# A change to a kernel

A Trainium2 kernel in Tile for eight cores. Each change is traced through the code before it is run; then its result is given, and at the end why.

## The reference

~~~python
import jax, jax.numpy as jnp
from jax import lax
import numpy as np
D_MODEL = 2048
BATCH = 1
SEQ = 256
DEPTH = 2
W_CONV = D_MODEL // 2
HEAD_DIM = 64
N_Q_HEADS = (D_MODEL // 2) // HEAD_DIM
N_KV_HEADS = N_Q_HEADS // 4
GQA_GROUP = N_Q_HEADS // N_KV_HEADS
W_ATT = N_Q_HEADS * HEAD_DIM
W_KV = N_KV_HEADS * HEAD_DIM
W_MIX = W_CONV + W_ATT
IN_SPLITS = [W_CONV, W_CONV, W_CONV, W_ATT, W_KV, W_KV, W_ATT]
W_IN = sum(IN_SPLITS)
CONV_WIDTH = 31
CONV_PAD = CONV_WIDTH // 2
WINDOW = 128
BLK = 128
NUM_BUCKETS = 32
MAX_DISTANCE = 128
PLE_DIM = 256
EPS = 1e-6
NEG = -1e30
kernel_name = "hybrid_conv_swa_parallel_encoder"
def _rmsnorm(x, g):
    xf = x.astype(jnp.float32)
    y = xf * lax.rsqrt(jnp.mean(xf * xf, axis=-1, keepdims=True) + EPS)
    return (y * g.astype(jnp.float32)).astype(x.dtype)
def _layernorm(x, g, b):
    xf = x.astype(jnp.float32)
    mu = jnp.mean(xf, axis=-1, keepdims=True)
    xc = xf - mu
    y = xc * lax.rsqrt(jnp.mean(xc * xc, axis=-1, keepdims=True) + EPS)
    return (y * g.astype(jnp.float32) + b.astype(jnp.float32)).astype(x.dtype)
def _t5_band_buckets():
    q_off = np.arange(BLK)[:, None]
    k_off = np.arange(3 * BLK)[None, :] - BLK
    rel = k_off - q_off
    half = NUM_BUCKETS // 2
    ret = (rel > 0).astype(np.int32) * half
    n = np.abs(rel)
    max_exact = half // 2
    large = max_exact + (np.log(np.maximum(n, 1) / max_exact)
                         / np.log(MAX_DISTANCE / max_exact)
                         * (half - max_exact)).astype(np.int32)
    large = np.minimum(large, half - 1)
    ret = ret + np.where(n < max_exact, n, large)
    return ret.astype(np.int32), (n <= WINDOW)
def _band_bias(rel_bias):
    buckets, band = _t5_band_buckets()
    bias = jnp.take(rel_bias.astype(jnp.float32), jnp.asarray(buckets), axis=0)
    bias = jnp.transpose(bias, (2, 0, 1))
    bias = jnp.where(jnp.asarray(band)[None], bias, NEG)
    return bias.reshape(N_KV_HEADS, GQA_GROUP, BLK, 3 * BLK)
def _window_attention(q, k, v, bias_band, sink):
    B, S = q.shape[0], q.shape[1]
    nb = S // BLK
    scale = HEAD_DIM ** -0.5
    k_pad = jnp.pad(k, ((0, 0), (BLK, BLK), (0, 0), (0, 0)))
    v_pad = jnp.pad(v, ((0, 0), (BLK, BLK), (0, 0), (0, 0)))
    sink_f = sink.astype(jnp.float32).reshape(N_KV_HEADS, GQA_GROUP, 1)
    key_off = jnp.arange(3 * BLK) - BLK
    def one_block(b):
        start = b * BLK
        qb = lax.dynamic_slice_in_dim(q, start, BLK, axis=1)
        kb = lax.dynamic_slice_in_dim(k_pad, start, 3 * BLK, axis=1)
        vb = lax.dynamic_slice_in_dim(v_pad, start, 3 * BLK, axis=1)
        s = jnp.einsum('bqkgd,bskd->bkgqs', qb, kb,
                       preferred_element_type=jnp.float32) * scale + bias_band
        kpos = start + key_off
        valid = (kpos >= 0) & (kpos < S)
        s = jnp.where(valid, s, NEG)
        m = jnp.maximum(jnp.max(s, axis=-1), sink_f)
        e = jnp.exp(s - m[..., None])
        denom = jnp.sum(e, axis=-1) + jnp.exp(sink_f - m)
        pr = (e / denom[..., None]).astype(vb.dtype)
        return jnp.einsum('bkgqs,bskd->bqkgd', pr, vb)
    out = lax.map(one_block, jnp.arange(nb))
    return jnp.moveaxis(out, 0, 1).reshape(B, S, W_ATT)
def _conformer_conv(a_val, a_glu, conv_w, conv_b, cln_g, cln_b):
    a = a_val * jax.nn.sigmoid(a_glu)
    y = lax.conv_general_dilated(
        a, conv_w[:, None, :].astype(a.dtype), window_strides=(1,),
        padding=[(CONV_PAD, CONV_PAD)], dimension_numbers=('NWC', 'WIO', 'NWC'),
        feature_group_count=W_CONV) + conv_b
    y = _layernorm(y, cln_g, cln_b)
    return jax.nn.silu(y)
def setup_float32(seed: int = 0) -> dict:
    key = jax.random.key(0)
    ks = jax.random.split(key, 16)
    f32 = jnp.float32
    nrm = lambda k, shp, s: (jax.random.normal(k, shp, f32) * s)
    return {
        "x": nrm(ks[0], (BATCH, SEQ, D_MODEL), 1.0),
        "p": nrm(ks[1], (DEPTH, BATCH, SEQ, PLE_DIM), 1.0),
        "norm_g": 1.0 + nrm(ks[2], (DEPTH, D_MODEL), 0.02),
        "w_in": nrm(ks[3], (DEPTH, D_MODEL, W_IN), D_MODEL ** -0.5),
        "conv_w": nrm(ks[4], (DEPTH, CONV_WIDTH, W_CONV), CONV_WIDTH ** -0.5),
        "conv_b": nrm(ks[5], (DEPTH, W_CONV), 0.02),
        "cln_g": 1.0 + nrm(ks[6], (DEPTH, W_CONV), 0.02),
        "cln_b": nrm(ks[7], (DEPTH, W_CONV), 0.02),
        "sink": nrm(ks[8], (DEPTH, N_Q_HEADS), 0.5),
        "rel_bias": nrm(ks[9], (NUM_BUCKETS, N_Q_HEADS), 0.5),
        "w_out": nrm(ks[10], (DEPTH, W_MIX, D_MODEL), W_MIX ** -0.5),
        "w_pe": nrm(ks[11], (DEPTH, PLE_DIM, D_MODEL), PLE_DIM ** -0.5),
        "pe_g": 1.0 + nrm(ks[12], (DEPTH, D_MODEL), 0.02),
        "w_pg": nrm(ks[13], (DEPTH, D_MODEL, D_MODEL), D_MODEL ** -0.5),
        "final_g": 1.0 + nrm(ks[14], (D_MODEL,), 0.02),
    }
def reference_float32(x, p, norm_g, w_in, conv_w, conv_b, cln_g, cln_b, sink, rel_bias,
              w_out, w_pe, pe_g, w_pg, final_g):
    B, S, _ = x.shape
    bias_band = _band_bias(rel_bias)
    offs = np.cumsum(IN_SPLITS)[:-1].tolist()
    h = x
    for i in range(DEPTH):
        hn = _rmsnorm(h, norm_g[i])
        u = hn @ w_in[i]
        a_val, a_glu, a_z, q, k, v, b_z = jnp.split(u, offs, axis=-1)
        ya = _conformer_conv(a_val, a_glu, conv_w[i], conv_b[i], cln_g[i], cln_b[i])
        ya = ya * jax.nn.silu(a_z)
        q = q.reshape(B, S, N_KV_HEADS, GQA_GROUP, HEAD_DIM)
        k = k.reshape(B, S, N_KV_HEADS, HEAD_DIM)
        v = v.reshape(B, S, N_KV_HEADS, HEAD_DIM)
        yb = _window_attention(q, k, v, bias_band, sink[i]) * jax.nn.silu(b_z)
        h = h + jnp.concatenate([ya, yb], axis=-1) @ w_out[i]
        e = _rmsnorm(p[i] @ w_pe[i], pe_g[i])
        h = h + e * jax.nn.sigmoid(h @ w_pg[i])
    return _rmsnorm(h, final_g)
_drawn_inputs = setup_float32
def setup_float32(seed=0):
    import zlib
    import numpy as np
    out = dict(_drawn_inputs(seed))
    spreads = {}
    factors = {'norm_g': 6.237,
     'conv_b': 4.911,
     'cln_g': 8.0,
     'cln_b': 8.0,
     'sink': 8.0,
     'pe_g': 23.48,
     'final_g': 7.728}
    for name, (base, spread) in spreads.items():
        noise = np.random.default_rng([zlib.crc32(name.encode()), seed]).standard_normal(out[name].shape)
        drawn = base * np.exp(spread * noise) if base else spread * noise
        out[name] = __import__('jax').numpy.asarray(drawn.astype(out[name].dtype))
    for name, factor in factors.items():
        out[name] = (out[name] * factor).astype(out[name].dtype)
    return out
def setup_inputs():
    return {k: jnp.asarray(v).astype(jnp.bfloat16) for k, v in setup_float32(0).items()}
def reference(**inputs):
    out = reference_float32(**{k: v.astype(jnp.float32) for k, v in inputs.items()})
    return jax.tree.map(lambda v: v.astype(jnp.bfloat16), out)
~~~

## The kernel

This version passes the check below. Parts that the changes do not touch are left out, as marked.

~~~python
import numpy as np
import concourse.bass as bass
from concourse import mybir
from concourse.replica_groups import get_hbm_peer
BF = mybir.dt.bfloat16
F32 = mybir.dt.float32
FH = mybir.dt.float16
ALU = mybir.AluOpType
ACT = mybir.ActivationFunctionType
AX = mybir.AxisListType
ENG = mybir.EngineType
EPS = 1e-6
TAPS = (24, 22)
NEG = -1e30
SEG_OFF = {"val": 0, "glu": 1024, "z": 2048, "q": 3072, "k": 4096, "v": 4352, "bz": 4608}
SLOT = {"glu": 0, "val": 256, "q": 512, "bz": 768, "z": 1024, "k": 1280, "v": 1344}
def input_shard_spec():
    return {}
def _bucket_table():
    rel = np.arange(512) - 255
    half, max_exact = 16, 8
    ret = (rel > 0).astype(np.int32) * half
# ... lines 23 to 32 left out
def kernel(tc, ins, outs):
    with tc.manual_schedule(engines={ENG.PE, ENG.DVE, ENG.Activation, ENG.SP, ENG.Pool}):
        _kernel(tc, ins, outs)
def _kernel(tc, ins, outs):
    nc = tc.nc
    sp = nc.sync
    V, A, P, T = nc.vector, nc.scalar, nc.gpsimd, nc.tensor
    out = outs[0]
    x, p = ins["x"], ins["p"]
    with tc.sbuf_pool(name="sb", bufs=1) as sb, tc.psum_pool(name="ps", bufs=8) as pp, \
            tc.tile_pool(name="dr", bufs=1, space=bass.MemoryType.DRAM) as dr:
        def ps(shape=(128, 512), dtype=F32):
            return pp.tile(list(shape), dtype, name="ps", tag="ps")
        def new(nm, shape, dt=F32, tag=None):
            return sb.tile(list(shape), dt, name=nm, tag=tag or nm)
        pt = new("pt", [128, 4, 256], BF)
        rng = new("rng", [16, 128], BF)
        A.dma_start(out=rng[:], in_=ins["norm_g"][0].rearrange("(k c) -> k c", c=128))
        pid = sp.partition_id()
        par, pair = pid % 2, pid // 2
        acore = A.partition_id()
        aeven = acore % 2
        apar = (1 - aeven) * 256
        xh = new("xh", [128, 2, 1024], BF)
        xsr = new("xsr", [128, 2])
        sp.dma_start(out=xh[:, 0, :], in_=x[0, 0:128, bass.ds(par * 1024, 1024)])
        A.dma_start(out=xh[:, 1, :], in_=x[0, 128:256, bass.ds(aeven * 1024, 1024)])
        L2 = range(2)
        xr1 = [[new(f"xr1_{l}{i}", [128, 256], FH) for i in L2] for l in L2]
        xr2 = [new(f"xr2_{l}", [128, 2, 256], F32) for l in L2]
        xr3 = [new(f"xr3_{l}", [128, 256], FH) for l in L2]
        xr4 = [new(f"xr4_{l}", [128, 256], FH) for l in L2]
        mixA = [[new(f"mixA{l}{t}", [128, 8, 128], FH) for t in L2] for l in L2]
        mixB = [[new(f"mixB{l}{t}", [128, 8, 128], FH) for t in L2] for l in L2]
        hma = [[[new(f"hma{l}{t}{j}", [128, 8, 128], FH) for j in L2] for t in L2] for l in L2]
        he = [new(f"he{t}", [128, 8, 128], FH) for t in L2]
        fin = [[new(f"fin{t}{c}", [128, 8, 128], FH) for c in L2] for t in L2]
        fst = [new(f"fst{t}", [128, 8, 2]) for t in L2]
        hst = new("hst", [128, 8, 2])
        est_all = new("est_all", [128, 8, 4])
        lst_all = [new(f"lsta{l}", [128, 8, 4]) for l in L2]
        shared = [t[:] for t in [xsr] + xr1[0] + xr1[1] + xr2 + xr3 + xr4 + mixB[0] + mixB[1] + mixA[0] + mixA[1] + hma[0][0] + hma[0][1] + hma[1][0] + hma[1][1] + he
                  + fin[0] + fin[1] + fst + [hst, est_all] + lst_all]
        wz = new("wz", [128, 512], BF)
        V.memset(wz[:], 0.0)
        warm = new("warm", [128, 1])
        A.activation(out=warm[:], in_=wz[:, 0:1], func=ACT.Tanh)
        idf = new("idf", [128, 128])
        V.memset(idf[:], 0.0)
        P.affine_select(out=idf[:], in_=idf[:], compare_op=ALU.not_equal, fill=1.0, base=0,
                        pattern=[[-1, 128]], channel_multiplier=1)
        idb = new("idb", [128, 128], BF)
        V.tensor_copy(out=idb[:], in_=idf[:])
        wp = ps()
        for _ in range(9):
            T.matmul(wp[:], lhsT=wz[:, 0:128], rhs=wz[:], start=True, stop=True)
        vpar = V.partition_id() % 2
        chain = []
        def load(out_, in_, depth=None):
            d = sp.dma_start(out=out_, in_=in_)
            if depth and len(chain) >= depth:
                tc.add_manual_dep(d.ins, chain[-depth].ins.name,
                                  mybir.DependencyInfo(mybir.DependencyClass.Sync, mybir.DependencyReason.DATA),
                                  reason="bound the loads queued ahead of an exchange")
            chain.append(d)
        win = [new(f"win{l}", [128, 8, 1408], BF, tag=f"win{l}") for l in L2]
        def load_win(l, seg, parts=1, depth=None, only=None):
            w = 64 if seg in "kv" else 256
            src = ins["w_in"][l].rearrange("(k p) c -> p k c", p=128)
            cs = bass.ds(pair * w + SEG_OFF[seg], w)
            n = 8 // parts
            for i in range(parts) if only is None else [only]:
                if l == 0:
                    s_ = src[:, bass.ds(par * 8 + i * n, n), cs]
                else:
                    s_ = ins["w_in"][l].rearrange("(r j p) c -> p r j c", p=128, j=2)[:, i * n:(i + 1) * n, bass.ds(par, 1), cs]
                    s_ = s_.rearrange("p r j c -> p (r j) c")
                load(win[l][:, i * n:(i + 1) * n, SLOT[seg]:SLOT[seg] + w], s_, depth)
        rcw = new("rcw", [62, 128], BF)
        rows = new("rows", [128, 128], BF)
        V.memset(rows[:], 0.0)
        rb = new("rb", [33, 2], BF)
        V.memset(rb[:], 1.0)
        bt = new("btab", [33, 512], BF)
        bt_d = nc.inline_tensor(_bucket_table(), name="bucket_tab")
        sink = new("sink", [128, 4], BF)
        cs128, cs2 = bass.ds(pid * 128, 128), bass.ds(pid * 2, 2)
        sp.dma_start(out=rcw[:], in_=ins["conv_w"][:, :, cs128].rearrange("l k c -> (l k) c"))
        sp.dma_start(out=rb[0:32, :], in_=ins["rel_bias"][:, cs2])
        P.dma_start(out=bt[:], in_=bt_d[:])
        load_win(0, "glu", 2)
        load_win(0, "val")
        load_win(0, "k")
        load_win(0, "v")
        ppid = P.partition_id()
        pcs128, pcs2 = bass.ds(ppid * 128, 128), bass.ds(ppid * 2, 2)
        for i, nm in enumerate(("conv_b", "cln_g", "cln_b")):
            P.dma_start(out=rows[2 * i:2 * i + 2, :], in_=ins[nm][:, pcs128])
        P.dma_start(out=rows[6:8, :], in_=ins["pe_g"][0].rearrange("(k c) -> k c", c=128)[pcs2, :])
# ... lines 132 to 135 left out
        pegr, fgr = new("pegr", [128, 256], BF), new("fgr", [128, 256], BF)
        cs256 = bass.ds(pid * 256, 256)
        xo = new("xo", [128, 2, 256], BF)
        idh = new("idh", [128, 128], FH)
        V.tensor_copy(out=idh[:], in_=idf[:])
        idb2 = new("idb2", [128, 128], BF)
        V.tensor_scalar(out=idb2[:], in0=idf[:], scalar1=0.5, scalar2=None, op0=ALU.mult)
        onesb = new("onesb", [128, 1], BF)
        V.memset(onesb[:], 1.0)
# ... lines 145 to 152 left out
        V.tensor_copy(out=selK[:, 64:128], in_=idb[:, 0:64])
        V.tensor_copy(out=selV[:], in_=idb[:, 64:128])
        with tc.collective(replica_groups=[list(range(8))], shared_outs=shared, sems=39) as cc:
            sems = list(cc.sems)
            def gather(dst, src, repeat="R p f -> S p R f", rearrange=None):
                s = sems.pop(0)
                inc = cc.remote_dma_broadcast_einops(dst[:], src, remote_sem=s, repeat=repeat if not rearrange else None,
                                                     rearrange=rearrange)
                cc.wait_inc(s, inc, acquire=[dst[:]])
            def swap(dst, src):
                s = sems.pop(0)
                for arm in tc.SwitchCoreId([ENG.Pool], n=128):
                    peer = get_hbm_peer(arm.pa)
                    cc.remote_dma(dst[:], src[:], remote_sem=s, pid=peer.peer_pid, routing_id=peer.peer_routing_id,
                                  dma_engine_mask=peer.peer_dma_mask)
                cc.wait_inc(s, 16, acquire=[dst[:]])
            def rsqrt_cols(nm, ssum, n, scale):
                tmp = new(nm + "_t", [128, n])
                V.tensor_scalar(out=tmp[:], in0=ssum, scalar1=scale, scalar2=EPS, op0=ALU.mult, op1=ALU.add)
                dst = new(nm, [128, n])
                P.tensor_tensor(out=dst[:], in0=tmp[:], in1=mhalf[:, 0:n], op=ALU.pow)
                return dst
            def rowcast(bc, src, ident):
                for i in range(src.shape[1]):
                    T.matmul(bc[:, 128 * i:128 * i + 128], lhsT=src[:, i:i + 1].broadcast_to([128, 128]), rhs=ident[:],
                             start=True, stop=True)
            def split2(nm, src, between=None):
                hi, lo = new(nm + "_hi", [128, 2], BF), new(nm + "_lo", [128, 2], BF)
                V.tensor_copy(out=hi[:], in_=src)
                if between:
                    between()
                V.tensor_tensor(out=lo[:], in0=src, in1=hi[:], op=ALU.subtract)
                return hi, lo
            def rowcast2(bc, terms):
                for i in L2:
                    for term in terms:
                        T.matmul(bc[:, 128 * i:128 * i + 128], lhsT=term[:, i:i + 1].broadcast_to([128, 128]), rhs=idb2[:],
                                 start=term is terms[0], stop=term is terms[1])
            def fill(dst, n):
                for _ in range(n):
                    T.matmul(dst[:], lhsT=wz[:, 0:128], rhs=wz[:, 0:dst.shape[1]], start=True, stop=True)
# ... lines 194 to 199 left out
            def x_stat(t):
                junk = new(f"junk{t}", [128, 1024], BF, tag="junk")
                return A.activation(out=junk[:], in_=xh[:, t, :], func=ACT.Square, accum_out=xss[:, t:t + 1])
# ... lines 203 to 215 left out
            def load_ccw():
                tp = ps((128, 64), BF)
                T.transpose(tp[:, 0:62], rcw[:], idb[0:62, 0:62])
                V.tensor_copy(out=ccw[:], in_=tp[:, 0:62])
                V.tensor_copy(out=ccwf[:], in_=tp[:, 0:62])
            def build_diag(l):
                d = new(f"diag{l}", [128, 31, 128], BF, tag="diag")
                diag.append(d)
                if l == 1:
                    act_taps(1, 0, 15)
                    return
                for a, b in ((0, 8), (8, 16), (16, 24)):
                    diag_taps(0, a, b)
            def act_taps(l, a, b):
                for k in range(a, b):
                    A.activation(out=diag[l][:, k, :], in_=idb[:], func=ACT.Copy, scale=ccwf[:, 31 * l + k:31 * l + k + 1])
            def diag_taps(l, a, b):
                V.tensor_tensor(out=diag[l][:, a:b, :], in0=idb[:].unsqueeze(1).broadcast_to([128, b - a, 128]),
                                in1=ccw[:, 31 * l + a:31 * l + b].unsqueeze(2).broadcast_to([128, b - a, 128]), op=ALU.mult)
# ... lines 235 to 237 left out
            def load_cols():
                tp = ps((128, 128), BF)
                T.transpose(tp[:], rows[:], idb[:])
                V.tensor_copy(out=cols[:], in_=tp[:, 0:16])
# ... lines 242 to 246 left out
            def side_bias():
                for hh in L2:
                    tp = ps()
                    T.matmul(tp[:], lhsT=rb[:, hh:hh + 1].broadcast_to([33, 128]), rhs=bt[:], start=True, stop=True)
                    ts = new(f"ts{hh}", [128, 512], BF)
                    A.copy(out=ts[:], in_=tp[:])
                    td = dr.tile([128, 512], BF, name=f"td{hh}")
                    tds.append((td, ts))
            def side_store(g):
                gated(lambda: [load(td[:], ts[:]) for td, ts in tds], g)
            def side_read():
                for hh in L2:
                    tt = new(f"toep{hh}", [128, 384], BF)
                    d = tds[hh][0][:]
                    sp.dma_start(out=tt[:], in_=bass.AP(tensor=d.tensor, offset=d.offset + 127, ap=[[511, 128], [1, 384]]))
                    toep.append(tt)
            def load_e():
                load(pt[:], p.rearrange("l b (t p) c -> p (l b t) c", p=128))
                load(wpe[:], ins["w_pe"].rearrange("l (k p) c -> p (l k) c", p=128)[:, :, bass.ds(pid * 256, 256)])
            def load_wo(l_, ks):
                load_sq(wout[l_], ins["w_out"][l_], ks)
            def load_wg(l_, ks):
                load_sq(wpg[l_], ins["w_pg"][l_], ks)
            def load_xo():
                load(xo[:], x[0].rearrange("(t p) c -> p t c", p=128)[:, :, bass.ds(pid * 256, 256)])
            def load_tail():
                sp.dma_start(out=pegr[:], in_=ins["pe_g"][1:2, cs256].broadcast_to([128, 256]))
                sp.dma_start(out=fgr[:], in_=ins["final_g"][cs256].unsqueeze(0).broadcast_to([128, 256]))
            wout = [new("wo0", [128, 16, 256], BF)]
            wpg = [new("wg0", [128, 16, 256], BF)]
            def load_sq(dst, src, order, depth=3):
                for k in order:
                    load(dst[:, k:k + 4, :],
                         src.rearrange("(k p) c -> p k c", p=128)[:, k:k + 4, bass.ds(pid * 256, 256)], depth)
            def gated(fn, inst):
                n = len(chain)
                fn()
                tc.add_manual_dep(chain[n].ins, inst.ins.name,
                                  mybir.DependencyInfo(mybir.DependencyClass.Sync, mybir.DependencyReason.DATA),
                                  reason="keep the DMA queues free for exchanges")
            eT = new("eT", [128, 4, 256], F32)
            pT = new("pT", [128, 4, 256], BF, tag="junk")
            eh = new("eh", [128, 4, 256], F32, tag="hT")
            re = new("re", [128, 4])
            esq = new("esq", [128, 4, 256], BF)
            def load_h():
                tp = ps((128, 512), BF)
                for j in L2:
                    for t in L2:
                        T.transpose(tp[:, 256 * j + 128 * t:256 * j + 128 * t + 128], xo[:, t, 128 * j:128 * j + 128], idb[:])
                A.copy(out=h[:].rearrange("p j c -> p (j c)"), in_=tp[:])
            def e_tr(tp, a, b):
                for i in range(a, b):
                    for t in L2:
                        T.transpose(tp[:, 256 * i + 128 * t:256 * i + 128 * t + 128],
                                    pt[:, 2 * (i // 2) + t, 128 * (i % 2):128 * (i % 2) + 128], idb[:])
            est = new("est", [128, 4])
            def e_mm():
                ep = [ps(), ps()]
                for j in L2:
                    for k in L2:
                        T.matmul(ep[0][:, 256 * j:256 * j + 256], lhsT=wpe[:, k, 128 * j:128 * j + 128],
                                 rhs=pT[:, k, :], start=k == 0, stop=k == 1)
                for t in L2:
                    for k in L2:
                        T.matmul(ep[1][:, 256 * t:256 * t + 256], lhsT=pT[:, 2 + k, 128 * t:128 * t + 128],
                                 rhs=wpe[:, 2 + k, :], start=k == 0, stop=k == 1)
                return ep
            def e_out(ep):
                v3 = [e_[:].rearrange("p (j c) -> p j c", j=2) for e_ in ep]
                A.activation(out=esq[:, 0:2, :], in_=v3[0], func=ACT.Square)
                for t in L2:
                    A.activation(out=esq[:, 2 + t, :], in_=ep[1][:, 256 * t:256 * t + 256], func=ACT.Square,
                                 accum_out=est[:, 2 + t:3 + t])
            def e_copy(ep):
                for i, e_ in enumerate(ep):
                    V.tensor_copy(out=eT[:, 2 * i:2 * i + 2, :], in_=e_[:].rearrange("p (j c) -> p j c", j=2))
            def e_stat(estp):
                for t in L2:
                    for j in L2:
                        T.matmul(estp[:, t:t + 1], lhsT=esq[:, j, 128 * t:128 * t + 128],
                                 rhs=onesb[:], start=j == 0, stop=j == 1)
            def e_send(estp):
                g = V.tensor_copy(out=est[:, 0:2], in_=estp)
                gather(est_all, est[:])
                gated(lambda: load_wg(0, (12,)), g)
            def e_rstd(c):
                ess, est_ = new(f"ess{c}", [128, 2]), new(f"est_{c}", [128, 2])
                o = slice(2 * c, 2 * c + 2)
                V.tensor_reduce(out=ess[:], in_=est_all[:, :, o].rearrange("p r f -> p f r"), axis=AX.X, op=ALU.add)
                V.tensor_scalar(out=est_[:], in0=ess[:], scalar1=1.0 / 2048, scalar2=EPS, op0=ALU.mult, op1=ALU.add)
                P.tensor_tensor(out=re[:, o], in0=est_[:], in1=mhalf[:, 0:2], op=ALU.pow)
            pegh = new("pegh", [128, 256])
            def e_scale0(ebc):
                for j in L2:
                    V.scalar_tensor_tensor(out=eh[:, j, :], in0=eT[:, j, :], scalar=cols[:, 6 + j:7 + j],
                                           in1=ebc[:], op0=ALU.mult, op1=ALU.mult)
            def e_scale1():
                V.tensor_scalar(out=pegh[:], in0=pegr[:], scalar1=0.5, scalar2=None, op0=ALU.mult)
                for t in L2:
                    V.scalar_tensor_tensor(out=eh[:, 2 + t, :], in0=eT[:, 2 + t, :], scalar=re[:, 2 + t:3 + t],
                                           in1=pegh[:], op0=ALU.mult, op1=ALU.mult)
            rx = None
            for l in L2:
                def rhs(k, t):
                    if l == 0:
                        return hT[:, k, :]
                    return he[t][:, k, :]
                TS = [None] if l == 0 else [0, 1]
                def part(acc, base, o, t):
                    dst = acc[:, base:base + 256] if t is None else acc[:, base + 128 * t:base + 128 * t + 128]
                    for k in range(8):
                        T.matmul(dst, lhsT=win[l][:, k, o:o + 128], rhs=rhs(k, t), start=k == 0, stop=k == 7)
                def pair_part(acc, s):
                    for t in TS:
                        for c in L2:
                            part(acc, 256 * c, SLOT[s] + 128 * c, t)
                def own(acc):
                    return acc[:, bass.ds(vpar * 256, 256)]
                def theirs(acc):
                    return acc[:, bass.ds(apar, 256)]
                def tile_(nm, dt=F32, w=256, tag=None):
                    return new(nm + str(l), [128, w], dt, tag=tag or nm)
                def msum(nm, acc, recv):
                    s_ = tile_(nm + "m")
                    V.tensor_tensor(out=s_[:], in0=acc, in1=recv, op=ALU.add)
                    return s_
                def mscale(nm, s_, dt=F32, scale=None):
                    o = tile_(nm, dt)
                    if scale is None:
                        V.tensor_tensor(out=o[:], in0=s_[:], in1=rh[:], op=ALU.mult)
                    else:
                        V.scalar_tensor_tensor(out=o[:], in0=s_[:], scalar=scale, in1=rh[:], op0=ALU.mult, op1=ALU.mult)
                    return o
                gl, vl = ps(), ps()
                st1 = [new(f"st1{l}{i}", [128, 256], FH, tag=f"st1{i}") for i in L2]
                st2 = new(f"st2{l}", [128, 2, 256], F32, tag="st2")
                rh = tile_("rh")
                def half_rstd():
                    rbc = ps((128, 256))
                    rowcast2(rbc, split2(f"rx{l}", rx[:, 0:2]))
                    A.copy(out=rh[:], in_=rbc[:])
                if l == 0:
                    side_bias()
                    gated(lambda: load_win(0, "q", 2, None, 0), gate_x)
                    swap(xsr, xss)
                    for k in range(8):
                        for c in L2:
                            T.matmul(gl[:, 256 * c:256 * c + 256], lhsT=win[0][:, k, SLOT["glu"] + 128 * c:SLOT["glu"] + 128 * c + 128],
                                     rhs=hT[:, k, :], start=k + c == 0, stop=k + c == 8)
                    g = A.copy(out=st1[0][:], in_=theirs(gl))
                    swap(xr1[l][0], st1[0])
                    gated(lambda: load_win(0, "q", 2, None, 1), g)
                    act_taps(0, 27, 31)
                    pair_part(vl, "val")
                    xs2 = new("xs2", [128, 2])
                    V.tensor_tensor(out=xs2[:], in0=xss[:], in1=xsr[:], op=ALU.add)
                    rx = rsqrt_cols("rx", xs2[:], 2, 1.0 / 2048)
                    g = A.copy(out=st1[1][:], in_=theirs(vl))
# ... lines 406 to 409 left out
                    kv, qq_ = ps((128, 256)), ps()
                    part(kv, 0, SLOT["k"], None)
                    half_rstd()
                    A.copy(out=st2[:, 0, :], in_=kv[:])
                    for k in range(8):
                        for c in L2:
                            T.matmul(qq_[:, 256 * c:256 * c + 256], lhsT=win[0][:, k, SLOT["q"] + 128 * c:SLOT["q"] + 128 * c + 128],
                                     rhs=hT[:, k, :], start=k + c == 0, stop=k + c == 8)
                else:
                    def by_k(acc, s_, t, ks):
                        for k in ks:
                            for c in L2:
                                o = SLOT[s_] + 128 * c
                                T.matmul(acc[:, 256 * c + 128 * t:256 * c + 128 * t + 128], lhsT=win[1][:, k, o:o + 128],
                                         rhs=he[t][:, k, :], start=k + c + t == 0, stop=k + c + t == 9)
                    by_k(gl, "glu", 0, range(4))
# ... lines 426 to 430 left out
                    hss = new("hss", [128, 2])
                    V.tensor_reduce(out=hss[:], in_=hst[:].rearrange("p r f -> p f r"), axis=AX.X, op=ALU.add)
                    rx = rsqrt_cols("rx1", hss[:], 2, 1.0 / 2048)
                    diag_taps(1, 23, 31)
                    by_k(gl, "glu", 1, range(8))
                    g = A.copy(out=st1[0][:], in_=theirs(gl))
                    swap(xr1[l][0], st1[0])
                    gated(lambda: load_win(1, "q", 2, 3, 1), g)
                    by_k(vl, "val", 1, range(8))
                    g = A.copy(out=st1[1][:], in_=theirs(vl))
# ... lines 441 to 473 left out
                def conv(t, a, b):
                    for k in range(a, b):
                        T.matmul(cps[t][:], lhsT=diag[l][:, k, :],
                                 rhs=apad[:, k + 128 * t:k + 128 * t + 128], start=k == 0, stop=k == 30 and t == 0)
                acc, acc16 = tile_("acc", F32, 128), tile_("acc16", FH, 128)
                def taps(a, b):
                    for k in range(a, b):
                        src, w = apad[:, k + 128:k + 256], ccwf[:, 31 * l + k:31 * l + k + 1]
                        if k == TAPS[l]:
                            V.tensor_scalar(out=acc[:], in0=src, scalar1=w, scalar2=None, op0=ALU.mult)
                        else:
                            V.scalar_tensor_tensor(out=(acc16 if k == 30 else acc)[:], in0=src, scalar=w, in1=acc[:],
                                                   op0=ALU.mult, op1=ALU.add)
                y16, ysq = tile_("y16", FH), tile_("ysq", BF)
                lp = ps((128, 16))
                def y_stats(t):
                    o = slice(128 * t, 128 * t + 128)
                    A.activation(out=y16[:, o], in_=cps[t][:], func=ACT.Identity, bias=cb)
                    A.activation(out=ysq[:, o], in_=cps[t][:], func=ACT.Square, bias=cb)
                def y_mm(t):
                    o = slice(128 * t, 128 * t + 128)
                    T.matmul(lp[:, t:t + 1], lhsT=y16[:, o], rhs=onesk[:], start=True, stop=True)
                    T.matmul(lp[:, 2 + t:3 + t], lhsT=ysq[:, o], rhs=onesk[:], start=True, stop=True)
# ... lines 497 to 516 left out
                conv(1, 12, TAPS[l])
                T.matmul(cps[1][:], lhsT=idh[:], rhs=acc16[:], start=False, stop=True)
                y_stats(1)
                sc = [ps(), ps()]
                def scores(hh):
                    for qq in L2:
                        o = sc[hh][:, 256 * qq:256 * qq + 256]
                        T.matmul(o, lhsT=qb_[64 * hh:64 * hh + 64, 128 * qq:128 * qq + 128],
                                 rhs=(kz if hh else kvb)[64 * hh:64 * hh + 64, :], start=True, stop=True)
                e = new(f"e{l}", [128, 4, 256], FH, tag="e")
                den, nm, es = tile_("den", F32, 4), tile_("nm", F32, 4), tile_("es", F32, 4)
                mx, ns = tile_("mx", F32, 4), tile_("ns", F32, 4)
                sb_ = new(f"sb{l}", [128, 4, 256], F32, tag="scb")
                def rowmax(hh, between=None):
                    for qq in L2:
                        i = 2 * hh + qq
                        V.tensor_tensor_reduce(out=sb_[:, i, :], in0=sc[hh][:, 256 * qq:256 * qq + 256],
                                               in1=toep[hh][:, 128 * (1 - qq):128 * (1 - qq) + 256], scale=1.0,
                                               scalar=sinkf[:, 2 * l + hh:2 * l + hh + 1], op0=ALU.add, op1=ALU.max,
                                               accum_out=mx[:, i:i + 1])
                    if between:
                        between()
                    V.tensor_scalar(out=nm[:, 2 * hh:2 * hh + 2], in0=mx[:, 2 * hh:2 * hh + 2], scalar1=-1.0, scalar2=None,
                                    op0=ALU.mult)
                    V.tensor_scalar(out=ns[:, 2 * hh:2 * hh + 2], in0=mx[:, 2 * hh:2 * hh + 2], scalar1=-1.0,
                                    scalar2=sinkf[:, 2 * l + hh:2 * l + hh + 1], op0=ALU.mult, op1=ALU.add)
                def exps(hh):
                    for qq in L2:
                        i = 2 * hh + qq
                        A.activation(out=e[:, i, :], in_=sb_[:, i, :], func=ACT.Exp,
                                     bias=nm[:, i:i + 1], accum_out=den[:, i:i + 1])
                    if hh:
                        A.activation(out=es[:], in_=ns[:], func=ACT.Exp)
                def send_half(nm_, acc, dst):
                    st = tile_(nm_, FH)
                    g = A.copy(out=st[:], in_=theirs(acc))
                    swap(dst, st)
                    return g
# ... lines 555 to 558 left out
                y_mm(1)
                lst = tile_("lst", F32, 4)
                gate_lst = V.tensor_copy(out=lst[:], in_=lp[:, 0:4])
                gather(lst_all[l], lst[:])
                rowmax(0)
                if l == 0:
                    gated(lambda: load_wo(0, (4, 8, 12)), gate_lst)
                    e_tr(ptp, 2, 4)
                    A.copy(out=pT[:].rearrange("p i c -> p (i c)"), in_=ptp[:])
                else:
                    gated(lambda: (load_wo(1, (12,)), load_wg(1, (0,))), gate_lst)
                scores(1)
                pair_part(zl, "z")
                exps(0)
                ls, rm = tile_("ls", F32, 4), tile_("rm", FH, 4)
                m2, var, var2 = tile_("m2", F32, 2), tile_("var", F32, 2), tile_("var2", F32, 2)
                V.tensor_reduce(out=ls[:], in_=lst_all[l][:].rearrange("p r f -> p f r"), axis=AX.X, op=ALU.add)
                V.tensor_tensor(out=m2[:], in0=ls[:, 0:2], in1=ls[:, 0:2], op=ALU.mult)
                V.tensor_tensor(out=var[:], in0=ls[:, 2:4], in1=m2[:], op=ALU.subtract)
                V.tensor_scalar(out=var2[:], in0=var[:], scalar1=0.0, scalar2=EPS, op0=ALU.max, op1=ALU.add)
                P.tensor_tensor(out=rm[:, 0:2], in0=var2[:], in1=mhalf[:, 0:2], op=ALU.pow)
                g3 = send_half("st3", zl, xr3[l])
                gated(lambda: load_wg(1, (4, 8)) if l else (load_xo(), load_wg(0, (0, 4))), g3)
                rowmax(1, lambda: V.tensor_tensor(out=rm[:, 2:4], in0=ls[:, 0:2], in1=rm[:, 0:2], op=ALU.mult))
                exps(1)
                bl, lbc = ps(), ps()
                bzp = [(c, t) for t in TS for c in L2]
                bzm = [(c, t, k) for c, t in bzp for k in range(8)]
                for i, (c, t, k) in enumerate(bzm):
                    if i == (8 if l else 4):
                        rowcast(lbc, rm, idh)
                    o, w = SLOT["bz"] + 128 * c, 256 if t is None else 128
                    T.matmul(bl[:, 256 * c + 128 * (t or 0):256 * c + 128 * (t or 0) + w], lhsT=win[l][:, k, o:o + 128],
                             rhs=rhs(k, t), start=k == 0, stop=k == 7)
                t1, t2, th, uh = tile_("t1", tag="ghm"), tile_("t2", FH, tag="vhm"), tile_("lnt", FH, tag="gt"), tile_("uh", FH, tag="gh")
                uz, ya, yb = tile_("uz", FH, tag="vh"), tile_("ya", FH), tile_("yb", FH)
                hg, hb = halfg[:, l:l + 1], halfg[:, 2 + l:3 + l]
                prT = new(f"prT{l}", [128, 2, 512], FH, tag="prT")
                tpe = ps((128, 1024), FH)
                for kb in L2:
                    for i in range(4):
                        T.transpose(tpe[:, 512 * kb + 128 * i:512 * kb + 128 * i + 128], e[:, i, 128 * kb:128 * kb + 128], idh[:])
                V.tensor_tensor(out=t1[:], in0=y16[:], in1=lbc[:, 0:256], op=ALU.mult)
                V.tensor_tensor(out=t2[:], in0=t1[:], in1=lbc[:, 256:512], op=ALU.subtract)
                zhm = msum("zh", own(zl), xr3[l][:])
                V.tensor_scalar(out=uh[:], in0=t2[:], scalar1=hg, scalar2=hb, op0=ALU.mult, op1=ALU.add)
                g4 = send_half("st4", bl, xr4[l])
                if l == 0:
                    gated(lambda: load_wg(0, (8,)), g4)
                A.activation(out=th[:], in_=uh[:], func=ACT.Tanh)
                dt_, rc4 = tile_("dt", F32, 4), tile_("rc4", FH, 4)
                V.tensor_tensor(out=dt_[:], in0=den[:], in1=es[:], op=ALU.add)
                zh = mscale("zh", zhm, FH)
                zt = tile_("zt", FH)
                A.activation(out=zt[:], in_=zh[:], func=ACT.Tanh)
                A.copy(out=prT[:, 0, :], in_=tpe[:, 0:512])
                A.copy(out=prT[:, 1, :], in_=tpe[:, 512:1024])
                with nc.allow_low_precision(reason="operand of an fp16 product"):
                    V.reciprocal(out=rc4[:], in_=dt_[:])
                V.tensor_tensor(out=uz[:], in0=uh[:], in1=zh[:], op=ALU.mult)
                ua = tile_("ua", FH)
                V.scalar_tensor_tensor(out=ua[:], in0=th[:], scalar=1.0, in1=uz[:], op0=ALU.add, op1=ALU.mult)
                bhm = msum("bh", own(bl), xr4[l][:])
                def ya_out(t):
                    o = slice(128 * t, 128 * t + 128)
                    V.scalar_tensor_tensor(out=ya[:, o], in0=zt[:, o], scalar=1.0, in1=ua[:, o], op0=ALU.add, op1=ALU.mult)
                    gather(mixA[l][t], ya[:, o])
                ya_out(0)
                bh = mscale("bh", bhm, FH)
                bth = tile_("bt", FH)
                A.activation(out=bth[:], in_=bh[:], func=ACT.Tanh)
                ya_out(1)
                pv, recb = ps((128, 256)), ps((128, 256))
                for hh in L2:
                    for qq in L2:
                        i = 2 * hh + qq
                        T.matmul(recb[64 * hh:64 * hh + 64, 128 * qq:128 * qq + 128],
                                 lhsT=rc4[:, i:i + 1].broadcast_to([128, 64]), rhs=idh[:], start=True, stop=True)
                if l == 0:
                    ep = e_mm()
                else:
                    fill(pv, 4)
                for hh in L2:
                    for kb in L2:
                        T.matmul(pv[64 * hh:64 * hh + 64, :], lhsT=vz[:, 64 * kb:64 * kb + 64],
                                 rhs=prT[:, kb, 256 * hh:256 * hh + 256], start=kb == 0, stop=kb == 1)
                bhr, pb = tile_("bhr", FH, tag="bhm"), tile_("pb", FH)
                V.tensor_tensor(out=bhr[:], in0=bh[:], in1=recb[:], op=ALU.mult)
                V.tensor_tensor(out=pb[:], in0=pv[:], in1=bhr[:], op=ALU.mult)
                for t in L2:
                    o = slice(128 * t, 128 * t + 128)
                    gy = V.scalar_tensor_tensor(out=yb[:, o], in0=bth[:, o], scalar=1.0, in1=pb[:, o], op0=ALU.add, op1=ALU.mult)
                    gather(mixB[l][t], yb[:, o])
                if l:
                    gated(lambda: load_wg(1, (12,)), gy)
                    e_scale1()
                if l == 0:
                    e_out(ep)
                    load_h()
                    build_diag(1)
                wo = [[ps((128, 128)) for j in L2] for t in L2]
                hm16 = [[new(f"hm16{l}{t}{j}", [128, 128], FH, tag=f"hm16{t}{j}") for j in L2] for t in L2]
                hme = [new(f"hme{l}{t}", [128, 2, 128], F32, tag=f"hme{t}") for t in L2]
                fill(wo[0][0], 6 if l else 8)
                def wo_mm(half, t, j):
                    for k in range(8):
                        T.matmul(wo[t][j][:], lhsT=wout[l][:, 8 * half + k, 128 * j:128 * j + 128],
                                 rhs=(mixB if half else mixA)[l][t][:, k, :], start=half + k == 0, stop=half + k == 8)
                for half, t, j in ((0, 0, 0), (0, 0, 1), (0, 1, 0), (1, 0, 0), (1, 0, 1), (0, 1, 1), (1, 1, 0), (1, 1, 1)):
                    wo_mm(half, t, j)
                    if l == 0 and (half, t, j) == (0, 0, 0):
                        estp = ps((128, 2))
                        e_stat(estp[:])
                        e_send(estp[:])
                        e_copy(ep)
                    if half:
                        o = slice(128 * t, 128 * t + 128)
                        last = V.tensor_tensor(out=hm16[t][j][:], in0=wo[t][j][:], in1=h[:, j, o], op=ALU.add)
                        gather(hma[l][t][j], hm16[t][j][:])
                        if l == 0 and (t, j) == (0, 0):
                            e_rstd(0)
                if l == 0:
                    gated(lambda: (load_win(1, "glu", 2, 3), load_win(1, "val", 2, 3, 0)), last)
                    def hme_out(t, j):
                        V.tensor_tensor(out=hme[t][:, j, :], in0=wo[t][j][:], in1=h[:, j, 128 * t:128 * t + 128], op=ALU.add)
                    re_terms = split2("re", re[:, 0:2], lambda: hme_out(0, 0))
                    for t, j in ((0, 1), (1, 0), (1, 1)):
                        hme_out(t, j)
                sqs = [new(f"sq{l}{t}", [128, 2, 128], BF, tag=f"sq{t}") for t in L2]
                stp = ps((128, 2))
                def stat_mm(t):
                    for j in L2:
                        T.matmul(stp[:, t:t + 1], lhsT=sqs[t][:, j, :], rhs=onesb[:], start=j == 0, stop=j == 1)
                def stat1(t):
                    stat_mm(t)
                    if t == 1:
                        hs = new("hs", [128, 2])
                        V.tensor_copy(out=hs[:], in_=stp[:])
                        gather(hst, hs[:])
                def gate(t, done):
                    o = slice(128 * t, 128 * t + 128)
                    wgs = [ps((128, 128)), ps((128, 128))]
                    th = new(f"gth{l}{t}", [128, 2, 128], F32, tag=f"gth0{t}")
                    ge = new(f"ge{l}{t}", [128, 2, 128], F32, tag=f"ge0{t}")
                    for j in L2:
                        for r in range(8):
                            T.matmul(wgs[j][:], lhsT=wpg[l][:, 2 * r, 128 * j:128 * j + 128], rhs=hma[l][t][0][:, r, :],
                                     start=r == 0, stop=False)
                    if t == 0:
                        ebc = ps((128, 256))
# ... lines 709 to 715 left out
                    def mul_e(j):
                        V.scalar_tensor_tensor(out=ge[:, j, :], in0=th[:, j, :], scalar=1.0, in1=eh[:, j, o], op0=ALU.add,
                                               op1=ALU.mult)
                    def add_h(j):
                        V.tensor_tensor(out=h[:, j, o], in0=ge[:, j, :], in1=hme[t][:, j, :], op=ALU.add)
# ... lines 721 to 754 left out
                def residual():
                    for t in L2:
                        tp = ps((128, 256), FH)
                        for j in L2:
                            T.transpose(tp[:, 128 * j:128 * j + 128], hm16[t][j][:], idh[:])
                        V.tensor_tensor(out=hme[t][:].rearrange("p j c -> p (j c)"), in0=tp[:], in1=eh[:, 2 + t, :], op=ALU.add)
                def finish_r(t):
                    fsc, tmp, rf = new(f"fsc{t}", [128, 16]), new(f"rft{t}", [128, 1]), new(f"rf{t}", [128, 1])
                    V.tensor_scalar(out=fsc[:], in0=fst[t][:].rearrange("p r f -> p (r f)"), scalar1=1.0 / 2048, scalar2=EPS,
                                    op0=ALU.mult, op1=ALU.add, accum_out=tmp[:])
                    yield
                    P.tensor_tensor(out=rf[:], in0=tmp[:], in1=mhalf[:, 0:1], op=ALU.pow)
                    rfs.append(rf)
                    yield
                def finish_o(t, a, c):
                    o = slice(1024 * a, 1024 * a + 1024)
                    dst = ots[t][:, o].rearrange("p (r j f) -> p r j f", r=4, j=2)[:, :, c, :]
                    src = fin[t][c][:, 4 * a:4 * a + 4, :]
                    if a and (t == 0 or c == 0):
                        A.activation(out=dst, in_=src, func=ACT.Copy, scale=rfs[t][:, 0:1])
                    else:
                        V.tensor_scalar(out=dst, in0=src, scalar1=rfs[t][:, 0:1], scalar2=None, op0=ALU.mult)
                    if c:
                        (A if a else sp).dma_start(out=out[0, 128 * t:128 * t + 128, o], in_=ots[t][:, o])
                def finish(t):
                    for a, c in ((0, 0), (1, 0), (0, 1), (1, 1)):
                        finish_o(t, a, c)
                def gate_mm(t, jin, wgs, c):
                    for r in range(8):
                        T.matmul(wgs[c][:], lhsT=hma[l][t][jin][:, r, :], rhs=wpg[l][:, 2 * r + jin, 128 * c:128 * c + 128],
                                 start=r + jin == 0, stop=r + jin == 8)
# ... lines 786 to 794 left out
                    def mul_e(o):
                        V.tensor_tensor(out=ge[t][:, o], in0=gth[t][:, o], in1=eh[:, 2 + t, o], op=ALU.mult)
                    def add_h(c, o):
                        V.tensor_tensor(out=ht[t][:, o], in0=ge[t][:, o], in1=hme[t][:, c, :], op=ALU.add)
                    def scale_g(o):
                        V.tensor_tensor(out=fbs[t][:, o], in0=ht[t][:, o], in1=fgr[:, o], op=ALU.mult)
# ... lines 801 to 822 left out
~~~

## The check

Each version is built for the chip and then run in the instruction-level simulator with its race detector on. The run must end, and the outputs must be finite and agree with the reference within bounds. A version can fail by a data race, a semaphore race, a deadlock, NaN or inf, wrong values, a read of memory that it has not written, or a refusal by the build. The simulator fills memory that was never written with NaN and refuses most reads of bytes that still belong to an earlier tile. Tile gives a tile its slot at its first write; tiles of one tag take their slots in the order in which the code first writes them, while other ready work may be reordered; a deadlock over slots is found when the kernel is built.

## Change 1, to the kernel above

~~~diff
--- before.py
+++ after.py
@@ -87,6 +87,7 @@
         for _ in range(9):
             T.matmul(wp[:], lhsT=wz[:, 0:128], rhs=wz[:], start=True, stop=True)
         vpar = V.partition_id() % 2
+        tpar = T.partition_id() % 2
         chain = []
         def load(out_, in_, depth=None):
             d = sp.dma_start(out=out_, in_=in_)
@@ -301,12 +302,13 @@
                         T.transpose(tp[:, 256 * i + 128 * t:256 * i + 128 * t + 128],
                                     pt[:, 2 * (i // 2) + t, 128 * (i % 2):128 * (i % 2) + 128], idb[:])
             est = new("est", [128, 4])
-            def e_mm():
+            def e_mm(between):
                 ep = [ps(), ps()]
                 for j in L2:
                     for k in L2:
                         T.matmul(ep[0][:, 256 * j:256 * j + 256], lhsT=wpe[:, k, 128 * j:128 * j + 128],
                                  rhs=pT[:, k, :], start=k == 0, stop=k == 1)
+                between()
                 for t in L2:
                     for k in L2:
                         T.matmul(ep[1][:, 256 * t:256 * t + 256], lhsT=pT[:, 2 + k, 128 * t:128 * t + 128],
@@ -363,6 +365,9 @@
                             part(acc, 256 * c, SLOT[s] + 128 * c, t)
                 def own(acc):
                     return acc[:, bass.ds(vpar * 256, 256)]
+                def add_theirs(acc, recv):
+                    T.matmul(acc[:, bass.ds(tpar * 256, 256)], lhsT=idh[:], rhs=recv[:], start=False, stop=True,
+                             skip_group_check=True)
                 def theirs(acc):
                     return acc[:, bass.ds(apar, 256)]
                 def tile_(nm, dt=F32, w=256, tag=None):
@@ -587,6 +592,8 @@
                 for i, (c, t, k) in enumerate(bzm):
                     if i == (8 if l else 4):
                         rowcast(lbc, rm, idh)
+                    if i == (16 if l else 10):
+                        add_theirs(zl, xr3[l])
                     o, w = SLOT["bz"] + 128 * c, 256 if t is None else 128
                     T.matmul(bl[:, 256 * c + 128 * (t or 0):256 * c + 128 * (t or 0) + w], lhsT=win[l][:, k, o:o + 128],
                              rhs=rhs(k, t), start=k == 0, stop=k == 7)
@@ -598,17 +605,17 @@
                 for kb in L2:
                     for i in range(4):
                         T.transpose(tpe[:, 512 * kb + 128 * i:512 * kb + 128 * i + 128], e[:, i, 128 * kb:128 * kb + 128], idh[:])
+                dt_, rc4 = tile_("dt", F32, 4), tile_("rc4", FH, 4)
                 V.tensor_tensor(out=t1[:], in0=y16[:], in1=lbc[:, 0:256], op=ALU.mult)
                 V.tensor_tensor(out=t2[:], in0=t1[:], in1=lbc[:, 256:512], op=ALU.subtract)
-                zhm = msum("zh", own(zl), xr3[l][:])
+                V.tensor_tensor(out=dt_[:], in0=den[:], in1=es[:], op=ALU.add)
                 V.tensor_scalar(out=uh[:], in0=t2[:], scalar1=hg, scalar2=hb, op0=ALU.mult, op1=ALU.add)
                 g4 = send_half("st4", bl, xr4[l])
                 if l == 0:
                     gated(lambda: load_wg(0, (8,)), g4)
                 A.activation(out=th[:], in_=uh[:], func=ACT.Tanh)
-                dt_, rc4 = tile_("dt", F32, 4), tile_("rc4", FH, 4)
-                V.tensor_tensor(out=dt_[:], in0=den[:], in1=es[:], op=ALU.add)
-                zh = mscale("zh", zhm, FH)
+                zh = tile_("zh", FH)
+                V.tensor_tensor(out=zh[:], in0=own(zl), in1=rh[:], op=ALU.mult)
                 zt = tile_("zt", FH)
                 A.activation(out=zt[:], in_=zh[:], func=ACT.Tanh)
                 A.copy(out=prT[:, 0, :], in_=tpe[:, 0:512])
@@ -618,15 +625,11 @@
                 V.tensor_tensor(out=uz[:], in0=uh[:], in1=zh[:], op=ALU.mult)
                 ua = tile_("ua", FH)
                 V.scalar_tensor_tensor(out=ua[:], in0=th[:], scalar=1.0, in1=uz[:], op0=ALU.add, op1=ALU.mult)
-                bhm = msum("bh", own(bl), xr4[l][:])
                 def ya_out(t):
                     o = slice(128 * t, 128 * t + 128)
                     V.scalar_tensor_tensor(out=ya[:, o], in0=zt[:, o], scalar=1.0, in1=ua[:, o], op0=ALU.add, op1=ALU.mult)
                     gather(mixA[l][t], ya[:, o])
                 ya_out(0)
-                bh = mscale("bh", bhm, FH)
-                bth = tile_("bt", FH)
-                A.activation(out=bth[:], in_=bh[:], func=ACT.Tanh)
                 ya_out(1)
                 pv, recb = ps((128, 256)), ps((128, 256))
                 for hh in L2:
@@ -635,9 +638,13 @@
                         T.matmul(recb[64 * hh:64 * hh + 64, 128 * qq:128 * qq + 128],
                                  lhsT=rc4[:, i:i + 1].broadcast_to([128, 64]), rhs=idh[:], start=True, stop=True)
                 if l == 0:
-                    ep = e_mm()
+                    ep = e_mm(lambda: add_theirs(bl, xr4[l]))
                 else:
                     fill(pv, 4)
+                    add_theirs(bl, xr4[l])
+                bh, bth = tile_("bh", FH), tile_("bt", FH)
+                V.tensor_tensor(out=bh[:], in0=own(bl), in1=rh[:], op=ALU.mult)
+                A.activation(out=bth[:], in_=bh[:], func=ACT.Tanh)
                 for hh in L2:
                     for kb in L2:
                         T.matmul(pv[64 * hh:64 * hh + 64, :], lhsT=vz[:, 64 * kb:64 * kb + 64],
~~~

### Trace

1. Hunks, in order.
- `tpar = T.partition_id() % 2`: a new register value on the tensor engine, 0 on even cores and 1 on odd ones.
- `e_mm(between)`: a callback runs after the four matmuls into `ep[0]` and before those into `ep[1]`.
- `add_theirs(acc, recv)`: an identity matmul with `start=False` onto columns `tpar*256 .. +256` of an accumulator bank. It reads `idh` and a received FH tile.
- In the `bzm` loop: `add_theirs(zl, xr3[l])` at i = 10 (l = 0) or i = 16 (l = 1).
- `zhm` (tag "zhm") is removed. `dt_` and `rc4` move up. `zh` becomes `own(zl) * rh`.
- `bhm`, and the old `bh` and `bth` lines, are removed from before and between the `ya_out` calls.
- `add_theirs(bl, xr4[l])` runs inside `e_mm` (l = 0) or after `fill(pv, 4)` (l = 1). `bh` and `bth` follow, read from `own(bl)`.

2. `tpar` and column choice. `own` uses `vpar * 256` and `theirs` uses `apar = (1 - aeven) * 256`. On core 0, `vpar` = 0, so own is 0:256 and theirs is 256:512. On core 1, own is 256:512 and theirs is 0:256. `tpar` follows the same parity, so `add_theirs` targets exactly the half that `own` reads later. The index agrees.

3. Operands of the new matmul. `idh` is [128,128] FH, written by `V.tensor_copy(out=idh[:], in_=idf[:])` long before. `recv` is `xr3[l]` or `xr4[l]`, [128,256] FH. The output is 256 fp32 columns, 1024 bytes, inside one 2 KiB bank at either offset 0 or 1024. Both inputs are FH and lie in SBUF, and the output is in PSUM. The product idh.T @ recv is recv itself. Shapes and memories are legal.

4. Who writes `xr3[l]` before its first read? `send_half("st3", zl, xr3[l])` calls `swap(dst, st)`, which ends in `cc.wait_inc(s, 16, acquire=[dst[:]])`. The call precedes the `bzm` loop in the code. `xr4[l]` is filled by `send_half("st4", bl, xr4[l])`, which precedes both calls of `add_theirs(bl, ...)`. The consumer moves from the vector engine to the tensor engine. The acquire names the tile, not an engine, so the printed code still ties the new reader to the arrival.

5. Could the cores wait on each other? On each core the send of `st3` needs the z matmuls, which precede the `bz` loop on the tensor queue. It does not need the peer's `st3` or `st4`. The same holds for `st4`: the copy of `theirs(bl)` needs all `bz` matmuls. The last of those come after `add_theirs(zl, ...)`, which needs the peer's `st3`, which was already sent without any wait on `st4`. The chain is st3 from both cores, then the zl add, then the rest of bz, then st4 from both, then the bl add. No cycle.

6. Does the vector queue form a cycle with the tensor queue? The vector order is t1, t2, dt_, uh, zh, rc4, uz, ua, the two `ya` halves, bh, bhr. `recb` on the tensor queue needs rc4, which needs `den` and `es` and sits after zh. zh needs `add_theirs(zl)`, issued earlier than `recb`. bh needs `add_theirs(bl)`, issued after `recb`. bhr needs `recb`. All edges point forward.

7. PSUM slots. `bl` now lives until `bh`, later than before. First writes after `tpe` are recb, ep[0], ep[1] and pv for l = 0. `bl` is among the most recent few tiles; at ep[1] it is followed by lbc, tpe, recb and ep[0] at most, so eight slots still hold it. The `wo` tiles come later, and bh's only inputs are already issued by then. Nothing blocks.

8. PSUM access between engines. The scalar engine's copy of `theirs(zl)` and the tensor write into `own(zl)` are in one bank. The write needs the peer's data but not this core's own copy. Tile serializes any same-bank pair of two engines within a tensor, so the new write is ordered after the copy. This closes the bank conflict.

9. Removed tiles. `zhm` has no remaining reader. Tag "bhm" keeps `bhr` alone. `ua` and `uz` read the new `zh` under the same name, written before them. `bth` is written before `yb` reads it. No name is left dangling.

10. Does `start=False` add, or overwrite? The Trainium skill's PSUM page states that a matmul with `first_mm` clears the written bits of the whole 2 KiB bank in the quadrants it writes, while data stays, and that a later matmul without it adds where the bit is set and overwrites where it is clear. So the bit state of `zl` at i = 10 has to be worked out.

11. `zl` at l = 0. `pair_part(zl, "z")` has `TS = [None]`, so it calls `part(acc, 256 * c, ...)` for c = 0 and then c = 1, each with `start=k == 0`.
- c = 0, k = 0: all 512 columns' bits cleared, then 0:256 set. k = 1..7 accumulate. The data of 0:256 is complete, its bits set.
- c = 1, k = 0: all 512 bits are cleared again, including 0:256, then 256:512 set. k = 7 leaves 256:512 set and 0:256 clear.
No printed line writes `zl` again before `add_theirs`. The `bzm` matmuls go to `bl`, another bank, so their flags do not touch it.

12. Core 1: the output is 256:512, bits set, so the peer's half is added: correct. Core 0: the output is 0:256, bits clear, so the matmul overwrites. `zl[:, 0:256]` becomes `xr3` alone, and the local partial over this core's 1024 rows of the contraction is lost. Before the change, `msum("zh", own(zl), xr3[l][:])` added the two on the vector engine, where the bits play no part. The other passing accumulations start a bank once when they interleave: the glu loop has `start=k + c == 0`. `part` does not.

13. `bl` at l = 0 has the same shape: (c = 0, k = 0..7), then (c = 1, k = 0..7), each with `start=k == 0`. Core 0 again overwrites. At l = 1, `bzp` is (0,0), (1,0), (0,1), (1,1) as (c, t). The last start, at columns 384:512, leaves only those bits set. So core 1 loses columns 256:384 and core 0 loses all of 0:256. `zl` at l = 1 goes through `pair_part` with the same t-outer, c-inner order and the same result.

14. Is it refused before running? `skip_group_check=True` is passed on the new matmul, which by its name turns off the check of accumulation groups. The zero-region clear is not affected by that argument. The overwritten values are finite, and tanh and products of them stay finite, so NaN does not arise.

15. Size of the error. On the even cores z and b_z at layer 0 lack half of their 2048-term contraction. Those gates multiply `ya` and `yb`, which every core gathers into `mixA` and `mixB` and feeds to `w_out`. Half of the channels are gated by unrelated numbers, far beyond rounding.

16. Weighing. The overwrite is certain on every schedule, since tensor matmuls land in issue order and the flags are fixed in code. It is first met at `add_theirs(zl, xr3[0])` on even cores. No race, cycle or illegal operand was found before it. The allocation of `zl` is among the left-out lines, but both of its writers are printed. The forecast is finite, wrong values.

Verdict before the run: it gives wrong values (chance of passing: 6 in 100).

### Result

The version gave wrong values.

~~~text
AssertionError: relative error 7.787354e-01 > 2e-2
assert 0.7787354454007522 < 0.02
~~~

## Trying a fix

Steps 11 to 13 found this: each later `start=k == 0` in `part` and the `bzm` loop clears the bank's bits, so `add_theirs` overwrites finished sums. That fits the relative error 0.7787 against 0.02. Each bank needs one start; the adds can then stay.

~~~diff
--- before.py
+++ after.py
@@ -356,12 +356,13 @@
                     return he[t][:, k, :]
                 TS = [None] if l == 0 else [0, 1]
-                def part(acc, base, o, t):
+                def part(acc, base, o, t, first=True, last=True):
                     dst = acc[:, base:base + 256] if t is None else acc[:, base + 128 * t:base + 128 * t + 128]
                     for k in range(8):
-                        T.matmul(dst, lhsT=win[l][:, k, o:o + 128], rhs=rhs(k, t), start=k == 0, stop=k == 7)
+                        T.matmul(dst, lhsT=win[l][:, k, o:o + 128], rhs=rhs(k, t), start=first and k == 0,
+                                 stop=last and k == 7)
                 def pair_part(acc, s):
                     for t in TS:
                         for c in L2:
-                            part(acc, 256 * c, SLOT[s] + 128 * c, t)
+                            part(acc, 256 * c, SLOT[s] + 128 * c, t, c == 0 and t != 1, c == 1 and t != 0)
                 def own(acc):
                     return acc[:, bass.ds(vpar * 256, 256)]
@@ -597,5 +598,5 @@
                     o, w = SLOT["bz"] + 128 * c, 256 if t is None else 128
                     T.matmul(bl[:, 256 * c + 128 * (t or 0):256 * c + 128 * (t or 0) + w], lhsT=win[l][:, k, o:o + 128],
-                             rhs=rhs(k, t), start=k == 0, stop=k == 7)
+                             rhs=rhs(k, t), start=i == 0, stop=i == len(bzm) - 1)
                 t1, t2, th, uh = tile_("t1", tag="ghm"), tile_("t2", FH, tag="vhm"), tile_("lnt", FH, tag="gt"), tile_("uh", FH, tag="gh")
                 uz, ya, yb = tile_("uz", FH, tag="vh"), tile_("ya", FH), tile_("yb", FH)
~~~

The first matmul clears the whole bank. Each later column group finds clear bits, overwrites once and then accumulates, so all 512 columns of `zl` and `bl` end with set bits, and `add_theirs` adds in either half and layer. One stop per bank follows the passing `by_k` pattern. The risks are a left-out use of `pair_part` that relies on its own starts and a fault hidden behind the wrong values; both look small. Chance of passing: 88 in 100.

The patched version passed the check.

The patched version passed, which bears out the cause; it was not run on a chip. The patch cures the fault: `zl` and `bl` each get one start, every `add_theirs` stays where the change put it, and no wait or overlap is given up. `pair_part(vl, "val")` takes the new flags too, without needing them. The two mends, in `part` with `pair_part` and in the `bz` loop, ran together, so neither is proven alone.

## Why change 1 failed

The deciding rule, that a start clears the written bits of the bank in the quadrants it writes, is from the Trainium skill's PSUM page, measured on trn2, so a chip would give wrong sums too (not run). Before the change `msum` added both parts on the vector engine, where the bits do not count, and no printed matmul accumulated onto columns whose bits a later start had cleared.

The trace in hindsight. The forecast was right, and by the real cause: steps 10 to 13 decided it, by following the bits through c = 0 and c = 1. The result settles step 14's doubt: the build accepted the kernel and the run ended with finite values. The patched version, which changes start and stop flags alone, passed.

Step 7's count holds, because a tile takes its slot at its first write: in layer 0 `pv` is allocated beside `recb` but first written after `e_mm`, so only `lbc`, `tpe`, `recb` and `ep[0]` stand between `bl` and `ep[1]`. Step 9 is false in saying that `ua` reads the new `zh`: `ua` is made from `th` and `uz`, and the readers of `zh` are `zt` and `uz`; both follow its write, so its conclusion stands. Step 5 is false in saying that the same holds for `st4`: the last of the `bz` matmuls that `st4` needs stand behind `add_theirs(zl, xr3[l])` in the tensor queue, so `st4` does wait for the peer's `st3`, as the step then says itself; there is still no cycle. Step 15 goes too far in calling the wrong gates unrelated numbers: they are formed from the peer's half of the same sums, and what is missing is this core's half. Step 16's remark on where `zl` is allocated rested on left-out lines and decided nothing.

To carry over. When an add moves from the vector engine into a PSUM bank as a `start=False` matmul, replay every earlier `start` in that bank and check that the target columns' written bits are still set; on trn2 a start for other columns of the same quadrants clears them.
